# A change to a kernel

A Trainium2 kernel in Tile. Each change is traced through the code before it is run; then its result is given, and at the end why.

## The inputs

From the reference program:

~~~python
D_MODEL = 1024
BATCH = 1
SEQ = 512
DEPTH = 1
CHUNK = 64
Q_BLOCK = 128
NORM_EPS = 1e-5
POOL_WIDTH = D_MODEL // 2
POOL_WINDOWS = (2, 4, 8, 16)
POOL_GROUPS = len(POOL_WINDOWS)
POOL_GROUP_DIM = POOL_WIDTH // POOL_GROUPS
DIFF_HEADS = 4
DIFF_HEAD_DIM = 64
DIFF_V_DIM = 2 * DIFF_HEAD_DIM
DIFF_WIDTH = DIFF_HEADS * DIFF_V_DIM
QK_WIDTH = DIFF_HEADS * 2 * DIFF_HEAD_DIM
MIX_WIDTH = POOL_WIDTH + DIFF_WIDTH
IN_WIDTH = POOL_WIDTH + 2 * QK_WIDTH + DIFF_WIDTH
ROT_DIM = DIFF_HEAD_DIM // 4
ROPE_THETA = 500000.0
MEM_LEN = 256
X_HEADS = 4
X_HEAD_DIM = D_MODEL // X_HEADS
N_EXPERTS = 32
TOP_K = 4
D_EXPERT = D_MODEL
SWIGLU_ALPHA = 1.702
SWIGLU_LIMIT = 7.0
EXPERT_BLOCK = 128
HEAD_DIM = 64
RWKV_HEADS = 12
RWKV_WIDTH = RWKV_HEADS * HEAD_DIM
DECAY_LORA = 64
ICLR_LORA = 64
GATE_LORA = 128
ATTN_GROUPS = ((128, 1), (512, 4), (2048, 16))
HEADS_PER_GROUP = 4
ATTN_HEADS = HEADS_PER_GROUP * len(ATTN_GROUPS)
ATTN_WIDTH = ATTN_HEADS * HEAD_DIM
ATTN_BLOCK = 128
def setup_inputs(seed=0):
    out = dict(first_inputs(seed))
    for name, value in second_inputs(seed + 1).items():
        if name != "x":
            out[name + "_2"] = value
    return out
def setup_inputs(seed=0):
    import zlib
    import numpy as np
    out = dict(_drawn_inputs(seed))
    spreads = {}
    factors = {'lambda_k2': 5.774,
     'xattn_norm_g': 8.0,
     'mem_norm_g': 6.171,
     'b_gu': 32.221,
     'b_down': 35.615,
     'g_post_mix_2': 3.784,
     'w2_2': 8.0,
     'lnx_w_2': 4.282,
     'lnx_b_2': 8.0,
     'g_pre_ffn_2': 2.891,
     'g_post_ffn_2': 3.934,
     'ffn_norm_g': 4.378,
     'b_router': 6.622}
    for name, (base, spread) in spreads.items():
        noise = np.random.default_rng([zlib.crc32(name.encode()), seed]).standard_normal(out[name].shape)
        drawn = base * np.exp(spread * noise) if base else spread * noise
        out[name] = __import__('jax').numpy.asarray(drawn.astype(out[name].dtype))
    for name, factor in factors.items():
        out[name] = (out[name] * factor).astype(out[name].dtype)
    return out
~~~

## The kernel

This version passes the check below. Parts that the changes do not touch are left out, as marked.

~~~python
import math
from contextlib import ExitStack
import ml_dtypes
import numpy as np
import concourse.bass as bass
import concourse.tile as tile
from concourse import mybir
from concourse.masks import make_identity
F32 = mybir.dt.float32
F32R = mybir.dt.float32r
BF16 = mybir.dt.bfloat16
I32 = mybir.dt.int32
# ... lines 13 to 17 left out
DRAM = bass.MemoryType.DRAM
S = 512
D = 1024
NT = 4
KD = 8
M = 256
E = 32
# ... lines 25 to 55 left out
def _consts():
# ... lines 57 to 65 left out
    cnt = np.stack([1.0 / np.minimum(np.arange(1, 17), w).astype(np.float32) for w in (2, 4, 8, 16)])
# ... lines 67 to 174 left out
def run(gen):
    for _ in gen:
        pass
class K:
    def __init__(self, tc, I, out, ctx):
        self.tc, self.nc, self.I, self.out, self.ctx = tc, tc.nc, I, out, ctx
        self.const = ctx.enter_context(tc.tile_pool(name="const", bufs=1))
        self.res = ctx.enter_context(tc.tile_pool(name="res", bufs=1))
        self.vecs = self.const.tile([128, NVEC], F32, name="vecs")
        self.ident = self.const.tile([128, 128], F32, name="ident")
        self.ones = self.const.tile([128, 512], F32, name="ones")
        self.xres = self.res.tile([128, NT, D], F32, name="xres")
        self.psp = ctx.enter_context(tc.tile_pool(name="psp", bufs=8, space=PSUM))
        self.dp = ctx.enter_context(tc.tile_pool(name="dp", bufs=1, space=DRAM))
# ... lines 189 to 191 left out
    def pool(self, c, name, **kw):
        return c.enter_context(self.tc.tile_pool(name=name, bufs=1, reuse_waits="tile", **kw))
# ... lines 194 to 198 left out
    def t(self, name, dt=F32, n=512):
        return self.tp.tile([128, 512], dt, tag="t", name=name, bufs=self.b_t)[:, :n]
    def bank(self):
        return self.psp.tile([128, 512], F32, tag="ps", name="ps")
    def small(self, name, shape, dt=F32, bufs=2):
        return self.mp.tile(shape, dt, tag=name, name=name, bufs=bufs)
    def load_consts(self):
        nc = self.nc
        for tt in range(NT):
# ... lines 208 to 211 left out
        self.mhalf = self.const.tile([128, NT], F32, name="mhalf")
# ... lines 213 to 226 left out
        hi = self.wp.tile([128, self.wide], F32R, tag="whi", name="whi", bufs=self.b_hl)
        lo = self.wp.tile([128, self.wide], F32R, tag="wlo", name="wlo", bufs=self.b_hl)
# ... lines 229 to 231 left out
    def weights(self, aps, n=None, ahead=1):
        q, i = [], 0
        for j in range(len(aps)):
            while i < len(aps) and i <= j + ahead:
                q.append(self.weight(aps[i], n))
                i += 1
            if self.bg is not None:
                self.bg(1.0)
            yield q.pop(0)
    def after(self, f):
        self.later.append(f)
    def run_later(self):
        fs, self.later = self.later, []
        for f in fs:
            f()
    def start(self, gen):
        self.active.append(gen)
        self.advance(gen)
# ... lines 250 to 254 left out
    def step(self):
        for gen in list(self.active):
            self.advance(gen)
    def drain(self):
        while self.active:
            self.step()
# ... lines 261 to 264 left out
        nc.tensor.matmul(ps, ah, bh, start=first, stop=False)
        nc.tensor.matmul(ps, ah, bl, start=False, stop=False)
        nc.tensor.matmul(ps, al, bh, start=False, stop=last)
# ... lines 268 to 270 left out
        for hi, lo in self.weights(wchunks, n, ahead):
# ... lines 272 to 282 left out
    def gemm_N(self, wchunks, x, ntt, evac, n=512, kk=2, tail=1, ahead=1):
        nc = self.nc
        pss = [self.bank() for _ in range(ntt)]
        nch = len(wchunks)
        held = []
        def part(c, hi, lo, tt):
            ts = slice(tt * 128, tt * 128 + 128)
# ... lines 290 to 294 left out
        for c, (hi, lo) in enumerate(self.weights(wchunks, kk * n, ahead)):
# ... lines 296 to 302 left out
        for tt in range(ntt):
# ... lines 304 to 309 left out
    def split(self, hi, lo, src, scale=None):
# ... lines 311 to 317 left out
    def square(self, ss, i, x):
        junk = self.small("junk", [128, 512], BF16, 1)
        self.nc.scalar.activation(out=junk, in_=x, func=AF.Square, accum_out=ss[:, i:i + 1])
    def sums(self):
        return self.small("ss", [128, 2], F32, 8)
# ... lines 323 to 329 left out
    def norm(self, xs, tt, eps, ev, ss=None):
        if ss is None:
            ss = self.sums()
# ... lines 333 to 337 left out
    def scale(self, r):
        dg = self.t("dg", n=128)
        self.nc.vector.tensor_scalar_mul(out=dg, in0=self.ident, scalar1=r)
        return dg
    def turn(self, terms, tt, ev):
        pss = []
        for kq in range(2):
            ps = self.bank()
            for k in range(4):
                c = slice(k * 128, k * 128 + 128)
                for i, (xs, dg) in enumerate(terms):
                    self.nc.tensor.matmul(ps[:, c], xs[kq][:, c], dg, start=i == 0, stop=i == len(terms) - 1)
            pss.append(ps)
        yield
        yield from ev(tt, pss)
    def halves(self, pool, nt, tag="h"):
        hi = [pool.tile([128, 4, nt * 128], F32R, tag=tag, name="hh", bufs=4) for _ in range(2)]
        lo = [pool.tile([128, 4, nt * 128], F32R, tag=tag, name="hl", bufs=4) for _ in range(2)]
        return hi, lo, (lambda k: hi[k // 4][:, k % 4, :], lambda k: lo[k // 4][:, k % 4, :])
    def evac_norm(self, hi, lo, a, b=None):
        nc = self.nc
        def f(tt, pss):
            ts = slice(tt * 128, tt * 128 + 128)
# ... lines 361 to 373 left out
    def x_half(self, tt, hf):
        return self.xres[:, tt, hf * 512:(hf + 1) * 512]
    def x_halves(self, tt):
        return [self.x_half(tt, hf) for hf in range(2)]
    def add_res(self, tt, ps, c0, n=512):
        x = self.xres[:, tt, c0:c0 + n]
        self.nc.vector.tensor_tensor(out=x, in0=x, in1=ps, op=ALU.add)
    def phase1(self):
        nc, tc, I = self.nc, self.tc, self.I
# ... lines 383 to 388 left out
        hi, lo, h = self.halves(hp, NT)
        ev = self.evac_norm(hi, lo, self.vec("attn_norm_g", 0, 8))
        for tt in range(NT):
            self.start(self.norm(self.x_halves(tt), tt, 1e-5, ev))
            self.step()
        self.drain()
        memt = []
        for tt in range(2):
# ... lines 397 to 401 left out
        def pool_evac(g, ps):
# ... lines 403 to 421 left out
            def product():
                ps2 = self.bank()
                nc.tensor.matmul(ps2, wpool[:, g * 128:(g + 1) * 128], mx, start=True, stop=True)
                mixh[g], mixl[g] = self.t("mixh", F32R), self.t("mixl", F32R)
                self.split(mixh[g], mixl[g], ps2, self.vec("pool_scale", g))
# ... lines 427 to 458 left out
        for tt in range(2):
            ss = self.sums()
# ... lines 461 to 469 left out
        at = lambda name, n=512: ap.tile([128, 512], F32, tag="at", name=name, bufs=16)[:, :n]
# ... lines 471 to 483 left out
        ev = self.evac_norm(mhi, mlo, self.vec("mem_norm_g", 0, 8))
        for tt in range(2):
            self.start(self.turn([(memn[tt], self.ident)], tt, ev))
        self.drain()
# ... lines 488 to 513 left out
        def scores(hh, qb):
            n = (qb + 1) * 128
            es, rs = [], []
# ... lines 517 to 546 left out
        def values(hh, aT):
            po = self.bank()
            ss = p.tile([128, NT], F32, tag="dss", name="dss", bufs=2)
# ... lines 550 to 572 left out
        ss = [self.sums() for _ in range(NT)]
        def first(tt, ps):
# ... lines 575 to 597 left out
        hi, lo, h = self.halves(hp, NT)
        ev = self.evac_norm(hi, lo, self.vec("xattn_norm_g", 0, 8))
        def last(tt, ps):
# ... lines 601 to 604 left out
        self.drain()
# ... lines 606 to 630 left out
    def phase2(self, cx, ox, c3, h):
        nc, I = self.nc, self.I
# ... lines 633 to 696 left out
        run(self.gemm_N([I["w_co"][1, c] for c in range(4)], o, NT, lambda tt, ps: self.start(self.route(tt, ps)), tail=3))
        self.drain()
        cx.close()
        self.route_end()
    def route_begin(self):
        nc, I = self.nc, self.I
        self.r = r = {}
        self.cx = ExitStack()
        xp = self.pool(self.cx, "xg", side="right")
        self.xg = [xp.tile([128, D], F32, name=f"xg{j}") for j in range(3)]
# ... lines 707 to 710 left out
        self.cr = ExitStack()
# ... lines 712 to 716 left out
        nc.vector.tensor_tensor(out=wr, in0=wr, in1=self.vec("ffn_norm_g", 0, 8).unsqueeze(2).to_broadcast([128, 8, E]), op=ALU.mult)
        r["wr"] = wr
        r["br"] = p.tile([128, E], F32, name="br")
        nc.scalar.dma_start(out=r["br"], in_=I["b_router"][0].partition_broadcast(128))
        r["bd"] = p.tile([32, D], F32, name="bd")
        nc.scalar.dma_start(out=r["bd"], in_=I["b_down"])
        r["gb"] = [self.t("gb") for _ in range(2)]
        for hf in range(2):
            nc.scalar.dma_start(out=r["gb"][hf], in_=I["rows"][0, hf * 512:(hf + 1) * 512].partition_broadcast(128))
# ... lines 726 to 728 left out
        r["list"] = None
        self.h3d = self.dp.tile([S, D], F32, name="h3d")
        self.gov = self.const.tile([128, NT, E], F32, name="gov")
        self.cmax_i = self.const.tile([128, 1], I32, name="cmax_i")
        self.tok_i = self.const.tile([128, E], I32, name="tok_i")
        self.tok_f = self.const.tile([128, E], F32, name="tok_f")
        self.gate = self.const.tile([128, E], F32, name="gate")
    def route(self, tt, ps):
        nc, tc = self.nc, self.tc
        p, r = self.rp, self.r
        self.add_res(tt, ps, 512)
        x = self.xres[:, tt, :]
        ss = self.sums()
        for hf in range(2):
            self.square(ss, hf, self.x_half(tt, hf))
        rs = self.rstd(ss, 1e-5)
        yield
        xT = [self.t("rxT") for _ in range(2)]
        for kq in range(2):
            ps = self.bank()
            for k in range(4):
                c = (kq * 4 + k) * 128
                nc.tensor.transpose(ps[:, k * 128:(k + 1) * 128], x[:, c:c + 128], self.ident)
            if kq:
                nc.scalar.copy(xT[kq], ps)
            else:
                nc.vector.tensor_copy(xT[kq], ps)
        yield
        pl = self.bank()[:, :E]
        for k in range(KD):
            nc.tensor.matmul(pl, xT[k // 4][:, (k % 4) * 128:(k % 4) * 128 + 128], r["wr"][:, k, :], start=k == 0, stop=k == KD - 1)
        for hf in range(2):
            h3 = self.t("h3")
            nc.vector.scalar_tensor_tensor(out=h3, in0=self.x_half(tt, hf), scalar=rs, in1=r["gb"][hf],
                                           op0=ALU.mult, op1=ALU.mult)
            nc.sync.dma_start(out=self.h3d[tt * 128:(tt + 1) * 128, hf * 512:(hf + 1) * 512], in_=h3)
        yield
        lg = p.tile([128, E], F32, tag="lg", name="lg", bufs=2)
        nc.vector.scalar_tensor_tensor(out=lg, in0=pl, scalar=rs, in1=r["br"], op0=ALU.mult, op1=ALU.add)
# ... lines 768 to 774 left out
        oneh = V[:, :, 2, :]
        nc.vector.tensor_tensor(out=oneh, in0=self.iota[:, :E].unsqueeze(1).to_broadcast([128, 4, E]),
                                in1=ef.unsqueeze(2).to_broadcast([128, 4, E]), op=ALU.is_equal)
        nc.vector.tensor_reduce(out=mask, in_=oneh.rearrange("p k e -> p e k"), axis=AX.X, op=ALU.add)
# ... lines 779 to 782 left out
        nc.scalar.activation(out=gt, in_=top[:, 0:4], func=AF.Exp, bias=gs, accum_out=gsum)
# ... lines 784 to 786 left out
        for t2 in range(tt):
            nc.tensor.matmul(pr, self.ones[:, 0:128], r["mask"][:, t2], start=False, stop=t2 == tt - 1)
        nc.vector.reciprocal(out=gsum, in_=gsum)
        nc.vector.tensor_scalar_mul(out=gt, in0=gt, scalar1=gsum)
        nc.vector.tensor_scalar_mul(out=V[:, :, 0, :], in0=oneh, scalar1=r["tokid"][:, tt:tt + 1])
        nc.vector.tensor_tensor(out=V[:, :, 1, :], in0=oneh, in1=gt.unsqueeze(2).to_broadcast([128, 4, E]), op=ALU.mult)
        yield
        tmk = p.tile([128, 4, E], F32, tag="tmk", name="tmk", bufs=2)
        nc.vector.tensor_tensor(out=tmk, in0=oneh, in1=pr.unsqueeze(1).to_broadcast([128, 4, E]), op=ALU.mult)
        nc.vector.tensor_reduce(out=rk, in_=tmk, axis=AX.X, op=ALU.add)
        sl = self.t("slots")
        nc.vector.tensor_tensor(out=sl.rearrange("p (k s) -> p k s", k=4), in0=self.iota[:, :128].unsqueeze(1).to_broadcast([128, 4, 128]),
                                in1=rk.unsqueeze(2).to_broadcast([128, 4, 128]), op=ALU.is_equal)
        yield
        if r["list"] is None:
            r["list"] = self.bank()
        pl = r["list"][:, :3 * E]
# ... lines 804 to 806 left out
    def route_end(self):
# ... lines 808 to 810 left out
        pl = r["list"]
# ... lines 812 to 817 left out
        self.gather(0)
        self.gather(1)
    def gather(self, e):
        self.nc.gpsimd.indirect_dma_start(
            out=self.xg[e % 3], out_offset=None, in_=self.h3d[:, :],
            in_offset=bass.IndirectOffsetOnAxis(ap=self.tok_i[:, e:e + 1], axis=0),
            bounds_check=S - 1, oob_is_err=False)
    def route_rest(self):
# ... lines 826 to 828 left out
        for tt in range(NT):
            nc.tensor.matmul(pc, self.ones[:, 0:128], r["mask"][:, tt], start=tt == 0, stop=tt == NT - 1)
        cmax = p.tile([128, 1], F32, name="cmax")
        nc.vector.tensor_reduce(out=cmax, in_=pc, axis=AX.X, op=ALU.max)
        nc.vector.tensor_copy(self.cmax_i, cmax)
# ... lines 834 to 837 left out
        for tt in range(NT):
            nc.vector.tensor_reduce(out=gd[:, tt], in_=G[:, tt].rearrange("p k e -> p e k"), axis=AX.X, op=ALU.add)
        pt = self.bank()
        for tt in range(NT):
            nc.tensor.transpose(pt[0:E, tt * 128:(tt + 1) * 128], gd[:, tt], self.ident)
        gT = self.t("gT")[0:E]
        nc.scalar.copy(gT, pt[0:E])
        for tt in range(NT):
            nc.vector.tensor_tensor(out=G[:, tt], in0=G[:, tt], in1=ovm[:, tt].unsqueeze(2).to_broadcast([128, 4, E]), op=ALU.mult)
            nc.vector.tensor_reduce(out=self.gov[:, tt], in_=G[:, tt].rearrange("p k e -> p e k"), axis=AX.X, op=ALU.add)
        for tt in range(NT):
            for hf in range(2):
                ps = self.bank()
                nc.tensor.matmul(ps, gT[:, tt * 128:(tt + 1) * 128], r["bd"][:, hf * 512:hf * 512 + 512], start=True, stop=True)
                self.add_res(tt, ps, hf * 512)
        self.cr.close()
    def ada(self):
        nc, I = self.nc, self.I
        p = self.mp
        c2 = p.tile([128, KD], F32, name="c2")
        nc.scalar.dma_start(out=c2, in_=I["c2"])
        cs = p.tile([128, KD], F32, name="cs")
        nc.scalar.activation(out=cs, in_=c2, func=AF.Silu)
        self.mod = self.const.tile([128, 48], F32, name="mod")
        self.gg = [[self.const.tile([128, 512], F32, name=f"gg{a}{b}") for b in range(2)] for a in range(2)]
        return self.ada_steps(cs)
    def ada_steps(self, cs):
        nc, I = self.nc, self.I
        p = self.mp
        for cc in range(6):
            acc = p.tile([128, 1024], F32, tag="acc", name="acc", bufs=1)
            for k in range(KD):
# ... lines 870 to 873 left out
                else:
                    nc.scalar.mul(raw, raw, cs[:, k:k + 1])
# ... lines 876 to 878 left out
            for j in range(8):
                nc.tensor.matmul(ps[:, j:j + 1], acc[:, j * 128:(j + 1) * 128], self.ones[:, 0:1], start=True, stop=True)
            nc.vector.tensor_tensor(out=self.mod[:, cc * 8:(cc + 1) * 8], in0=ps[:, 0:8], in1=self.vec("b_ada_2", cc * 8, 8), op=ALU.add)
            if cc % 3 == 2:
                a = cc // 3
                for hf in range(2):
                    br = self.t("brow")[0:1]
                    c0 = cc * 1024 + hf * 512
                    nc.scalar.dma_start(out=br, in_=I["b_ada"][:, c0:c0 + 512])
                    ps = self.bank()
                    nc.tensor.matmul(ps, self.ones[:, 0:128], acc[:, hf * 512:hf * 512 + 512], start=True, stop=False)
                    nc.tensor.matmul(ps, self.ones[0:1, 0:128], br, start=False, stop=True)
                    gp = self.t("gp")
                    nc.scalar.dma_start(out=gp, in_=I["rows"][2 + a, hf * 512:(hf + 1) * 512].partition_broadcast(128))
                    nc.vector.tensor_tensor(out=self.gg[a][hf], in0=ps, in1=gp, op=ALU.mult)
            yield 1.0
    def stage_a(self):
        with ExitStack() as c:
            self.pools(c, "A", 28, 4, 3)
            self.bg = Fill(self.ada())
            self.phase2(*self.phase1())
# ... lines 900 to 964 stand in the diff
        for c in range(4):
            cs = slice(c * 512, c * 512 + 512)
            raw = self.t("braw")
            for r0 in (0, 32):
                nc.scalar.dma_start(out=raw[r0:r0 + 32], in_=I["b_gu"][:, cs])
            nc.scalar.copy(bhl[:, cs], raw[0:64])
            nc.gpsimd.tensor_tensor(out=bhl[32:64, cs], in0=raw[32:64], in1=bhl[32:64, cs], op=ALU.subtract)
        sel = xp.tile([64, E], F32R, name="bsel")
        nc.vector.tensor_tensor(out=sel[0:32], in0=self.ident[0:32, 0:32], in1=self.ident[0:32, 32:64], op=ALU.add)
        nc.vector.tensor_tensor(out=sel[32:64], in0=self.ident[32:64, 32:64], in1=self.ident[32:64, 0:32], op=ALU.add)
        self.bhl, self.bsel = bhl, sel
    def bias_mm(self, ps, e, c0):
        self.nc.tensor.matmul(ps, self.bsel[:, e:e + 1].to_broadcast([64, 128]), self.bhl[:, c0:c0 + 512],
                              start=False, stop=True)
    def phase4(self):
        nc, tc, I = self.nc, self.tc, self.I
        p = self.mp
        def xT(e):
            x = self.xg[e % 3]
            hi = [self.t("xTh", F32R) for _ in range(2)]
            lo = [self.t("xTl", F32R) for _ in range(2)]
            for b in range(2):
                ps = self.bank()
                for k in range(4):
# ... lines 989 to 996 stand in the diff
                    kk = 2 * c + k
                    xs = slice((kk % 4) * 128, (kk % 4) * 128 + 128)
                    a = (x[0][kk // 4][:, xs], x[1][kk // 4][:, xs])
                    for g, ps in enumerate(pss):
                        nc.tensor.matmul(ps, a[0], hi[:, k, g], start=kk == 0, stop=False)
                        nc.tensor.matmul(ps, a[0], lo[:, k, g], start=False, stop=False)
# ... lines 1003 to 1011 stand in the diff
            nc.vector.tensor_scalar_min(out=g_, in0=pss[0], scalar1=7.0)
            nc.vector.tensor_scalar(out=u_, in0=pss[1], scalar1=7.0, scalar2=-7.0, op0=ALU.min, op1=ALU.max)
            nc.scalar.activation(out=g_, in_=g_, func=AF.Silu, scale=1.702)
            nc.vector.scalar_tensor_tensor(out=h, in0=u_, scalar=1.0, in1=g_, op0=ALU.add, op1=ALU.mult)
            return h
        def hT(h):
            hi, lo = self.t("hTh", F32R), self.t("hTl", F32R)
            ps = self.bank()
            for k in range(4):
# ... lines 1021 to 1029 stand in the diff
            for g in range(2):
                hi, lo = self.t("yh", F32R), self.t("yl", F32R)
                gate = self.gate[:, e:e + 1]
                if e == E - 1:
                    self.split(hi, lo, py[g], gate)
                else:
                    y = self.t("y")
                    nc.scalar.activation(out=y, in_=py[g], func=AF.Copy, scale=gate)
                    nc.scalar.copy(hi, y)
# ... lines 1039 to 1091 stand in the diff
        nc.vector.scalar_tensor_tensor(out=a, in0=self.mod[:, scale * 8:scale * 8 + 8], scalar=1.0, in1=self.vec(gname, 0, 8),
# ... lines 1093 to 1131 stand in the diff
        DP = self.dp
        t4 = lambda name: sp.tile([128, 1024], F32, tag="t4", name=name, bufs=self.b_t4)
        self.dAM = DP.tile([8, 128, 12, 64], F32, name="dAM")
        self.dMR = DP.tile([8, 128, 12, 64], F32, name="dMR")
        self.dBK = DP.tile([8, 128, 6, 128], F32, name="dBK")
        self.dV = DP.tile([8, 128, 6, 128], F32, name="dV")
        self.dR = DP.tile([8, 128, 6, 64], F32, name="dR")
        self.dN = DP.tile([12, 8, 64, 64], F32, name="dN")
        self.dG = DP.tile([6, 128, 512], F32, name="dG")
        self.dBV = DP.tile([6, 128, 512], F32, name="dBV")
        strict, incl = self.cst(sp, "strict"), self.cst(sp, "incl")
# ... lines 1143 to 1163 left out
        def shift_evac(j, ps):
            f = order[j]
            t = self.t("sh")
            nc.scalar.activation(out=t, in_=ps, func=AF.Copy, scale=omu[:, f:f + 1])
# ... lines 1168 to 1170 left out
        gemm = Fill(self.gemm_T([I["w_sh"][j] for j in range(20)], h, KD, S, shift_evac))
# ... lines 1172 to 1176 left out
        def take(f):
            used.append(f)
            return P.pop(f)
# ... lines 1180 to 1183 left out
        nc.scalar.activation(out=pg, in_=pg, func=AF.Tanh, scale=0.5)
        nc.vector.tensor_scalar(out=pg, in0=pg, scalar1=0.5, scalar2=0.5, op0=ALU.mult, op1=ALU.add)
        W = {}
        def lora(q):
            fs = slice(q * 128, q * 128 + 128)
            ps = self.bank()
            nc.tensor.matmul(ps, wa2[0:64, fs], wa[0:64], start=True, stop=True)
            w = self.t("w")
            nc.scalar.activation(out=w, in_=ps, func=AF.Tanh, bias=hw0[:, q:q + 1], scale=0.5)
            ps = self.bank()
            nc.tensor.matmul(ps, wa2[64:128, fs], wa[64:128], start=True, stop=True)
            a = self.t("a")
            nc.scalar.activation(out=a, in_=ps, func=AF.Tanh, bias=ha0[:, q:q + 1], scale=0.5)
            ps = self.bank()
            nc.tensor.matmul(ps, g2[:, fs], pg, start=True, stop=True)
            gt = self.t("gt")
            nc.scalar.copy(gt, ps)
            nc.sync.dma_start(out=self.dG[q], in_=gt)
            nc.vector.tensor_scalar(out=a, in0=a, scalar1=0.5, scalar2=0.5, op0=ALU.mult, op1=ALU.add)
            nc.scalar.activation(out=w, in_=w, func=AF.Exp, scale=cdec, bias=bdec)
# ... lines 1204 to 1209 left out
            nc.vector.tensor_copy(self.PC[:, q, :].unsqueeze(2), P3[:, :, 63:64])
# ... lines 1211 to 1227 left out
        def operands(q, kk):
            a, Pc, iP = W.pop(q)
# ... lines 1230 to 1243 left out
            for h2 in range(2):
                r = slice(64 * h2, 64 * h2 + 64)
# ... lines 1246 to 1264 left out
        def tokens(q, src, dst):
            nat = t4("nat")
            for b in range(2):
                ps = self.bank()
                for c in range(4):
                    cc = (b * 4 + c) * 128
                    nc.tensor.transpose(ps[:, c * 128:(c + 1) * 128], src[:, cc:cc + 128], self.ident)
                nc.scalar.copy(nat[:, b * 512:(b + 1) * 512], ps)
            nc.sync.dma_start(out=dst[:, :, q, :].rearrange("c p t -> p c t"), in_=nat.rearrange("p (c t) -> p c t", c=8))
        def products(q, AR, BK):
# ... lines 1275 to 1279 left out
            for h2 in range(2):
                own = slice(64 * h2, 64 * h2 + 64)
                oth = slice(64 - 64 * h2, 128 - 64 * h2)
                nc.gpsimd.tensor_copy(AM4[own, :, h2], AR4[own, :, 0, :])
                for b in range(2):
# ... lines 1285 to 1290 left out
                    cs = slice(b * 4, b * 4 + 4)
                    bc = lambda m, r: m[r].unsqueeze(1).to_broadcast([m[r].shape[0], 4, 64])
                    nc.vector.tensor_tensor(out=MR4[:, cs, h2], in0=p4[:, :, 1, :], in1=bc(incl, slice(0, 128)), op=ALU.mult)
                    nc.vector.tensor_tensor(out=AM4[oth, cs, h2], in0=p4[oth, :, 0, :], in1=bc(strict, oth), op=ALU.mult)
                    nc.vector.tensor_tensor(out=NT3[own, cs], in0=p4[own, :, 0, :], in1=bc(strict, own), op=ALU.mult)
            for h2 in range(2):
                own = slice(64 * h2, 64 * h2 + 64)
                nc.sync.dma_start(out=self.dN[2 * q + h2].rearrange("c s t -> s c t"), in_=NT3[own])
            for src, dst in ((MR4, self.dMR), (AM4, self.dAM)):
                nc.sync.dma_start(out=dst[:, :, 2 * q:2 * q + 2, :].rearrange("c p h t -> p c h t"), in_=src)
        lora(0)
        prev = None
        for q in range(7):
# ... lines 1304 to 1306 left out
            if prev is not None:
# ... lines 1308 to 1313 left out
            if prev is not None:
# ... lines 1315 to 1324 left out
    def rwkv_inverse(self, sp):
        nc = self.nc
        DP = self.dp
# ... lines 1328 to 1332 left out
        for b in range(2):
# ... lines 1334 to 1337 left out
            for t in range(1, 32):
                prv = pr[:, :t * t].rearrange("p (s u) -> p s u", s=t)
                nc.vector.tensor_tensor(out=prv, in0=U[:, 0:t, 0:t],
                                        in1=Nt[:, 0:t, t].unsqueeze(1).to_broadcast([96, t, t]), op=ALU.mult)
# ... lines 1342 to 1392 left out
    def rwkv_chain(self, sp):
# ... lines 1394 to 1397 left out
        ch = lambda name: sp.tile([128, 768], F32, tag="ch", name=name, bufs=8)
# ... lines 1399 to 1412 left out
        for c in range(8):
# ... lines 1414 to 1446 left out
            half, cc = c // 4, c % 4
# ... lines 1448 to 1453 left out
    def rwkv_out(self, half):
        nc = self.nc
        hs = slice(half * 256, half * 256 + 256)
# ... lines 1457 to 1469 left out
        ps = self.bank()
        for d in range(3):
            nc.tensor.matmul(ps[0:6], self.ind[:, 6 * d:6 * d + 6], ld[d][2], start=d == 0, stop=d == 2)
        rs = self.t("ors")[0:6]
# ... lines 1474 to 1487 left out
        nc, I = self.nc, self.I
# ... lines 1489 to 1508 left out
        nc, I = self.nc, self.I
# ... lines 1510 to 1518 left out
    def attn(self, sp, ap):
# ... lines 1520 to 1562 left out
        def values(j, pT):
# ... lines 1564 to 1568 left out
            for g in range(2):
                hd = 4 * (g + 1) + j
# ... lines 1571 to 1582 left out
        def step(j, b):
            if s2:
                jb, *a = s2.pop()
                pe.setdefault(jb, []).append(weigh(*a))
            if s1:
                jb, *a = s1.pop()
                s2.append((jb, *exps(*a)))
            if b < 4 and j < 4:
                s1.append((j, *scores(j, b)))
# ... lines 1592 to 1613 left out
    def post_norm(self, tt, y0, ps, gg, ss, out=None):
# ... lines 1615 to 1620 left out
        for hf, y in enumerate((y0, y1)):
# ... lines 1622 to 1626 left out
    def stage_p(self):
        nc, tc, I = self.nc, self.tc, self.I
# ... lines 1629 to 1632 left out
        ch = ExitStack()
        hp = self.pool(ch, "hP", side="right")
        hi, lo, h = self.halves(hp, NT)
# ... lines 1636 to 1693 left out
        with ExitStack() as c2:
# ... lines 1695 to 1699 left out
            for q in range(6):
                for half in range(2):
                    hs = slice(half * 256, half * 256 + 256)
# ... lines 1703 to 1714 left out
            ys, ss = {}, [self.sums() for _ in range(NT)]
            m = (lambda k: mh[k], lambda k: ml[k])
            def first(tt, ps):
# ... lines 1718 to 1723 left out
            ev = self.evac_norm(hi, lo, a, b)
            def last(tt, ps):
# ... lines 1726 to 1728 left out
            self.drain()
        c.close()
        return cf, h
    def stage_f(self, cf, h):
        nc, I = self.nc, self.I
        with ExitStack() as c:
# ... lines 1735 to 1746 left out
            ys, ss = {}, [self.sums() for _ in range(NT)]
# ... lines 1748 to 1756 left out
            for j in range(2):
                parts.clear()
                def last(tt, ps, j=j):
# ... lines 1760 to 1764 left out
            self.drain()
# ... lines 1766 to 1776 left out
    arrays, I = {}, {}
# ... lines 1778 to 1780 left out
        I[name] = nc.dram_tensor("in_" + name, a.shape, mybir.dt.from_np(a.dtype), kind="ExternalInput").ap()
# ... lines 1782 to 1786 left out
~~~

## The check

Each version is built for the chip and then run in the instruction-level simulator with its race detector on. The run must end, and the outputs must be finite and agree with the reference within bounds. A version can fail by a data race, a semaphore race, a deadlock, NaN or inf, wrong values, a read of memory that it has not written, or a refusal by the build. The simulator fills memory that was never written with NaN and refuses most reads of bytes that still belong to an earlier tile. Tile gives a tile its slot at its first write; tiles of one tag take their slots in the order in which the code first writes them, while other ready work may be reordered; a deadlock over slots is found when the kernel is built.

## Change 1, to the kernel above

~~~diff
--- before.py
+++ after.py
@@ -900,65 +900,66 @@
             self.bg.flush()
             self.bg = None
             self.route_rest()
-    def overflow(self):
+    def overflow(self, cnt):
         nc, tc, I = self.nc, self.tc, self.I
-        cnt = nc.values_load(self.cmax_i[0:1, 0:1], min_val=0, max_val=S)
-        with tc.If(cnt > 128):
-            with ExitStack() as c:
-                p = c.enter_context(tc.tile_pool(name="ov", bufs=1))
-                xT = p.tile([128, KD, S], F32, name="ovx")
+        xd = self.dp.tile([KD, 128, S], F32, name="ovx")
+        hd = self.dp.tile([KD, 128, S], F32, name="ovh")
+        with tc.If(cnt > 128), ExitStack() as c:
+            p = self.pool(c, "ov")
+            new = lambda name: p.tile([128, 512], F32, tag="ov", name=name, bufs=13)
+            for tt in range(NT):
+                for b in range(2):
+                    x, xT = new("ovr"), new("ovt")
+                    nc.sync.dma_start(out=x, in_=self.h3d[tt * 128:(tt + 1) * 128, b * 512:b * 512 + 512])
+                    ps = self.bank()
+                    for k in range(4):
+                        nc.tensor.transpose(ps[:, k * 128:(k + 1) * 128], x[:, k * 128:(k + 1) * 128], self.ident)
+                    nc.scalar.copy(xT, ps)
+                    nc.sync.dma_start(out=xd[b * 4:b * 4 + 4, :, tt * 128:(tt + 1) * 128].rearrange("k p t -> p k t"),
+                                      in_=xT.rearrange("p (k t) -> p k t", k=4))
+            with tc.For_i(0, E, 1) as e:
+                g = p.tile([128, NT], F32, name="ovg")
+                nc.vector.tensor_copy(g.unsqueeze(2), self.gov[:, :, bass.ds(e, 1)])
+                def product(src, x, bias=None):
+                    pss = [[self.bank() for _ in range(2)] for _ in range(NT)]
+                    for k in range(KD):
+                        xk = new("ovk")
+                        nc.sync.dma_start(out=xk, in_=x[k])
+                        for j in range(2):
+                            w = new("ovw")
+                            c = (k % 2) * 1024 + j * 512
+                            nc.sync.dma_start(out=w, in_=src(k // 2)[:, c:c + 512])
+                            for tt in range(NT):
+                                nc.tensor.matmul(pss[tt][j], xk[:, tt * 128:(tt + 1) * 128], w, start=k == 0,
+                                                 stop=bias is None and k == KD - 1)
+                    for j in range(2 if bias is not None else 0):
+                        br = new("ovb")[0:1]
+                        nc.sync.dma_start(out=br, in_=I["b_gu"][bass.ds(e, 1), bias + j * 512:bias + j * 512 + 512])
+                        for tt in range(NT):
+                            nc.tensor.matmul(pss[tt][j], self.ones[0:1, 0:128], br, start=False, stop=True)
+                    return pss
+                for half in range(2):
+                    pss = product(lambda c: I["w_gu"][bass.ds(e, 1), half, c].squeeze(0), xd, half * 1024)
+                    hs = []
+                    for tt in range(NT):
+                        a, u, hb = new("ova"), new("ovu"), new("ovhb")
+                        nc.vector.tensor_scalar_min(out=a, in0=pss[tt][0], scalar1=7.0)
+                        nc.vector.tensor_scalar(out=u, in0=pss[tt][1], scalar1=7.0, scalar2=-7.0, op0=ALU.min, op1=ALU.max)
+                        nc.scalar.activation(out=a, in_=a, func=AF.Silu, scale=1.702)
+                        nc.vector.scalar_tensor_tensor(out=hb, in0=u, scalar=1.0, in1=a, op0=ALU.add, op1=ALU.mult)
+                        hs.append(hb)
+                    for k in range(4):
+                        ps = self.bank()
+                        for tt in range(NT):
+                            nc.tensor.transpose(ps[:, tt * 128:(tt + 1) * 128], hs[tt][:, k * 128:(k + 1) * 128], self.ident)
+                        hT = new("ovhT")
+                        nc.scalar.mul(hT, ps, 1.0 / 1.702)
+                        nc.sync.dma_start(out=hd[half * 4 + k], in_=hT)
+                pss = product(lambda c: I["w_down"][bass.ds(e, 1), c].squeeze(0), hd)
                 for tt in range(NT):
-                    xr = p.tile([128, D], F32, tag="ovr", name="ovr", bufs=1)
-                    nc.sync.dma_start(out=xr, in_=self.h3d[tt * 128:(tt + 1) * 128, :])
-                    for b in range(2):
-                        ps = self.bank()
-                        for k in range(4):
-                            nc.tensor.transpose(ps[:, k * 128:(k + 1) * 128], xr[:, (b * 4 + k) * 128:(b * 4 + k + 1) * 128], self.ident)
-                        nc.scalar.copy(xT[:, b * 4:b * 4 + 4, tt * 128:(tt + 1) * 128], ps.rearrange("p (k t) -> p k t", k=4))
-                with tc.For_i(0, E, 1) as e:
-                    hT = p.tile([128, KD, S], F32, name="ovh")
-                    g = p.tile([128, NT], F32, name="ovg")
-                    nc.vector.tensor_copy(g.unsqueeze(2), self.gov[:, :, bass.ds(e, 1)])
-                    br = p.tile([1, 2 * D], F32, name="ovb")
-                    nc.sync.dma_start(out=br, in_=I["b_gu"][bass.ds(e, 1), :])
-                    def product(src, nch, x, c0=None):
-                        pss = [[self.bank() for _ in range(2)] for _ in range(NT)]
-                        for ch in range(nch):
-                            w = p.tile([128, 2048], F32, tag="ovw", name="ovw", bufs=2)
-                            nc.sync.dma_start(out=w, in_=src(ch))
-                            w4 = w.rearrange("p (k g c) -> p k g c", k=2, g=2)
-                            for k in range(2):
-                                for tt in range(NT):
-                                    for j in range(2):
-                                        nc.tensor.matmul(pss[tt][j], x[:, 2 * ch + k, tt * 128:(tt + 1) * 128], w4[:, k, j],
-                                                         start=ch == 0 and k == 0, stop=c0 is None and ch == nch - 1 and k == 1)
-                        for tt in range(NT if c0 is not None else 0):
-                            for j in range(2):
-                                nc.tensor.matmul(pss[tt][j], self.ones[0:1, 0:128], br[:, c0 + j * 512:c0 + j * 512 + 512],
-                                                 start=False, stop=True)
-                        return pss
-                    for half in range(2):
-                        pss = product(lambda ch: I["w_gu"][bass.ds(e, 1), half, ch].squeeze(0), 4, xT, half * 1024)
-                        hs = []
-                        for tt in range(NT):
-                            a = p.tile([128, 512], F32, tag="ova", name="ova", bufs=2)
-                            u = p.tile([128, 512], F32, tag="ovu", name="ovu", bufs=2)
-                            nc.vector.tensor_scalar_min(out=a, in0=pss[tt][0], scalar1=7.0)
-                            nc.vector.tensor_scalar(out=u, in0=pss[tt][1], scalar1=7.0, scalar2=-7.0, op0=ALU.min, op1=ALU.max)
-                            nc.scalar.activation(out=a, in_=a, func=AF.Silu, scale=1.702)
-                            hb = p.tile([128, 512], F32, tag="ovhb", name="ovhb", bufs=4)
-                            nc.vector.scalar_tensor_tensor(out=hb, in0=u, scalar=1.0, in1=a, op0=ALU.add, op1=ALU.mult)
-                            hs.append(hb)
-                        for k in range(4):
-                            ps = self.bank()
-                            for tt in range(NT):
-                                nc.tensor.transpose(ps[:, tt * 128:(tt + 1) * 128], hs[tt][:, k * 128:(k + 1) * 128], self.ident)
-                            nc.scalar.mul(hT[:, half * 4 + k, :], ps, 1.0 / 1.702)
-                    pss = product(lambda ch: I["w_down"][bass.ds(e, 1), ch].squeeze(0), 4, hT)
-                    for tt in range(NT):
-                        for j in range(2):
-                            x = self.x_half(tt, j)
-                            nc.vector.scalar_tensor_tensor(out=x, in0=pss[tt][j], scalar=g[:, tt:tt + 1], in1=x, op0=ALU.mult, op1=ALU.add)
+                    for j in range(2):
+                        x = self.x_half(tt, j)
+                        nc.vector.scalar_tensor_tensor(out=x, in0=pss[tt][j], scalar=g[:, tt:tt + 1], in1=x, op0=ALU.mult, op1=ALU.add)
     def moe_bias(self, xp):
         nc, I = self.nc, self.I
         bhl = xp.tile([64, 2 * D], F32R, name="bhl")
@@ -989,8 +990,8 @@
                     nc.tensor.transpose(ps[:, k * 128:(k + 1) * 128], x[:, (b * 4 + k) * 128:(b * 4 + k + 1) * 128], self.ident)
                 self.split(hi[b], lo[b], ps)
             return hi, lo
-        def product(pss, chunks, x, last=False):
-            for c, (hi, lo) in enumerate(self.weights(chunks)):
+        def product(pss, weights, x, last=False):
+            for c, (hi, lo) in enumerate(weights):
                 hi = hi.rearrange("p (k g c) -> p k g c", k=2, g=2)
                 lo = lo.rearrange("p (k g c) -> p k g c", k=2, g=2)
                 for k in range(2):
@@ -1003,9 +1004,11 @@
                     for g, ps in enumerate(pss):
                         nc.tensor.matmul(ps, a[1], hi[:, k, g], start=False, stop=last and kk == 7)
                 self.step()
+                if c == 1:
+                    self.run_later()
         def gu(e, x, half):
             pss = [self.bank(), self.bank()]
-            product(pss, [I["w_gu"][e, half, c] for c in range(4)], x)
+            product(pss, self.weights([I["w_gu"][e, half, c] for c in range(4)]), x)
             for g, ps in enumerate(pss):
                 self.bias_mm(ps, e, half * 1024 + g * 512)
             g_, u_, h = self.t("g_"), self.t("u_"), self.t("hb")
@@ -1021,9 +1024,10 @@
                 nc.tensor.transpose(ps[:, k * 128:(k + 1) * 128], h[:, k * 128:(k + 1) * 128], self.ident)
             self.split(hi, lo, ps, 1.0 / 1.702)
             return hi, lo
-        def down(e, hts):
+        def down(e, hts, w=None):
             py = [self.bank(), self.bank()]
-            product(py, [I["w_down"][e, c] for c in range(4)], list(zip(*hts)), True)
+            w = w or self.weights([I["w_down"][e, c] for c in range(4)])
+            product(py, w, list(zip(*hts)), True)
             oneh = self.t("oneh", F32R)
             nc.vector.tensor_scalar(out=oneh, in0=self.iota, scalar1=self.tok_f[:, e:e + 1], scalar2=None, op0=ALU.is_equal)
             ys = []
@@ -1039,53 +1043,77 @@
                     nc.gpsimd.tensor_tensor(out=lo, in0=y, in1=hi, op=ALU.subtract)
                 ys.append((hi, lo))
             return oneh, ys
-        def spread(rows, last=False):
+        def to_tokens(ps, rows, tt, g, start=True):
+            for i, (oneh, ys) in enumerate(rows):
+                for k in range(2):
+                    nc.tensor.matmul(ps, oneh[:, tt * 128:tt * 128 + 128], ys[g][k], start=start and i == 0 and k == 0,
+                                     stop=i == len(rows) - 1 and k == 1)
+        def spread(rows):
             yield
             for tt in range(NT):
-                ts = slice(tt * 128, tt * 128 + 128)
                 for g in range(2):
-                    ps = self.bank()
-                    for i, (oneh, ys) in enumerate(rows):
-                        for k in range(2):
-                            nc.tensor.matmul(ps, oneh[:, ts], ys[g][k], start=i == 0 and k == 0,
-                                             stop=i == len(rows) - 1 and k == 1)
-                    if last:
-                        self.add_res(tt, ps, g * 512)
-                    else:
-                        t = self.t("yt")
-                        nc.scalar.copy(t, ps)
-                        x = self.x_half(tt, g)
-                        nc.gpsimd.tensor_tensor(out=x, in0=x, in1=t, op=ALU.add)
+                    ps, t = self.bank(), self.t("yt")
+                    to_tokens(ps, rows, tt, g)
+                    nc.scalar.copy(t, ps)
+                    x = self.x_half(tt, g)
+                    nc.gpsimd.tensor_tensor(out=x, in0=x, in1=t, op=ALU.add)
                     yield
+        def last_rows(rows):
+            gb = [self.t("fgb") for _ in range(2)]
+            for g in range(2):
+                nc.scalar.dma_start(out=gb[g], in_=I["rows"][1, g * 512:g * 512 + 512].partition_broadcast(128))
+            yield
+            for tt in range(NT):
+                ss = self.fs[:, 4 * tt:4 * tt + 4]
+                for g in range(2):
+                    ps, x = self.bank(), self.x_half(tt, g)
+                    nc.tensor.matmul(ps, self.ident, x, start=True, stop=False)
+                    to_tokens(ps, rows, tt, g, False)
+                    self.square(ss, g, ps)
+                    nc.vector.tensor_tensor(out=x, in0=ps, in1=gb[g], op=ALU.mult)
+                for g in range(2):
+                    self.square(ss, 2 + g, self.x_half(tt, g))
+            yield
+        self.fs = self.const.tile([128, 4 * NT], F32, name="fs")
+        cnt = None
         xs = {0: xT(0)}
         h0, rows = {}, []
-        for e in range(E + 1):
-            if e < E:
-                hA = gu(e, xs[e], 0)
+        for e in range(E):
+            hA = gu(e, xs[e], 0)
+            if e == 0:
+                cnt = nc.values_load(self.cmax_i[0:1, 0:1], min_val=0, max_val=S)
             if e > 0:
                 ht = [hT(t) for t in h0.pop(e - 1)]
-            if e < E:
-                hB = gu(e, xs.pop(e), 1)
-                h0[e] = (hA, hB)
-                if e + 2 < E:
-                    self.gather(e + 2)
-                if e + 1 < E:
-                    xs[e + 1] = xT(e + 1)
+            hB = gu(e, xs.pop(e), 1)
+            h0[e] = (hA, hB)
+            if e + 2 < E:
+                self.gather(e + 2)
+            if e + 1 < E:
+                xs[e + 1] = xT(e + 1)
             if e > 0:
+                if e == E - 1:
+                    last = []
+                    self.after(lambda: last.extend(hT(t) for t in h0.pop(e)))
                 rows.append(down(e - 1, ht))
-                if len(rows) == 2 or e == E:
-                    self.start(spread(rows, e == E))
+                if len(rows) == 2 or e == E - 1:
+                    self.start(spread(rows))
                     rows = []
-            if e == E - 1 and rows:
-                self.start(spread(rows))
-                rows = []
+        w = self.weights([I["w_down"][E - 1, c] for c in range(4)], ahead=2)
+        first = next(w)
         self.drain()
+        self.overflow(cnt)
+        def again():
+            yield first
+            yield from w
+        g = last_rows(rows)
+        next(g)
+        rows.append(down(E - 1, last, again()))
+        run(g)
     def stage_m(self):
         with ExitStack() as c:
             self.pools(c, "M", 24, 4, 3, 2048)
             self.phase4()
         self.cx.close()
-        self.overflow()
     def mod_cols(self, gname, shift, scale):
         nc = self.nc
         a = self.small("modA", [128, KD], F32, 2)
@@ -1093,39 +1121,25 @@
                                        op0=ALU.add, op1=ALU.mult)
         return a, self.mod[:, shift * 8:shift * 8 + 8]
     def combine(self, ev):
-        nc, I = self.nc, self.I
-        with ExitStack() as c:
-            cp = self.pool(c, "comb")
-            gb = cp.tile([128, D], F32, name="fgb")
-            nc.scalar.dma_start(out=gb, in_=I["rows"][1, :].partition_broadcast(128))
-            def chain(tt):
-                x = self.x_halves(tt)
-                ss = [self.sums() for _ in range(2)]
-                for hf in range(2):
-                    self.square(ss[0], hf, x[hf])
-                    nc.vector.tensor_tensor(out=x[hf], in0=x[hf], in1=gb[:, hf * 512:hf * 512 + 512], op=ALU.mult)
-                yield
-                for hf in range(2):
-                    self.square(ss[1], hf, x[hf])
-                m = cp.tile([128, 2], F32, tag="m", name="m", bufs=NT)
-                r = cp.tile([128, 2], F32, tag="r", name="r", bufs=NT)
-                for i in range(2):
-                    nc.gpsimd.tensor_scalar(out=m[:, i:i + 1], in0=ss[i][:, 0:1], scalar1=ss[i][:, 1:2], scalar2=1.0 / D,
-                                            op0=ALU.add, op1=ALU.mult)
-                nc.gpsimd.tensor_scalar_add(out=m[:, 0:1], in0=m[:, 0:1], scalar1=1e-5)
-                nc.gpsimd.tensor_scalar(out=m[:, 1:2], in0=m[:, 0:1], scalar1=1e-6, scalar2=m[:, 1:2], op0=ALU.mult, op1=ALU.add)
-                nc.gpsimd.tensor_tensor(out=r[:, 1:2], in0=m[:, 1:2], in1=self.mhalf[:, 0:1], op=ALU.pow)
-                rs.append((m, r))
-                yield
-                yield from self.turn([(x, self.scale(r[:, 1:2]))], tt, ev)
-            rs = []
-            for tt in range(NT):
-                self.start(chain(tt))
-                self.step()
-            self.drain()
-            for tt, (m, r) in enumerate(rs):
-                nc.gpsimd.tensor_tensor(out=r[:, 0:1], in0=m[:, 0:1], in1=self.mhalf[:, 0:1], op=ALU.pow)
-                nc.gpsimd.tensor_scalar_mul(out=self.xres[:, tt, :], in0=self.xres[:, tt, :], scalar1=r[:, 0:1])
+        nc = self.nc
+        s = self.fs.rearrange("p (t i h) -> p t i h", t=NT, i=2)
+        m = self.small("fm", [128, NT, 2], F32, 1)
+        r = self.small("fr", [128, NT, 2], F32, 1)
+        def chain(tt):
+            for i in range(2):
+                nc.gpsimd.tensor_scalar(out=m[:, tt, i:i + 1], in0=s[:, tt, i, 0:1], scalar1=s[:, tt, i, 1:2], scalar2=1.0 / D,
+                                        op0=ALU.add, op1=ALU.mult)
+            nc.gpsimd.tensor_scalar_add(out=m[:, tt, 0:1], in0=m[:, tt, 0:1], scalar1=1e-5)
+            nc.gpsimd.tensor_scalar(out=m[:, tt, 1:2], in0=m[:, tt, 0:1], scalar1=1e-6, scalar2=m[:, tt, 1:2], op0=ALU.mult, op1=ALU.add)
+            nc.gpsimd.tensor_tensor(out=r[:, tt, 1:2], in0=m[:, tt, 1:2], in1=self.mhalf[:, 0:1], op=ALU.pow)
+            yield
+            yield from self.turn([(self.x_halves(tt), self.scale(r[:, tt, 1:2]))], tt, ev)
+        for tt in range(NT):
+            self.start(chain(tt))
+        self.drain()
+        nc.gpsimd.tensor_tensor(out=r[:, :, 0], in0=m[:, :, 0], in1=self.mhalf, op=ALU.pow)
+        for tt in range(NT):
+            nc.gpsimd.tensor_scalar_mul(out=self.xres[:, tt, :], in0=self.xres[:, tt, :], scalar1=r[:, tt, 0:1])
     def rwkv_prep(self, h, sp, fill):
         nc, tc, I = self.nc, self.tc, self.I
         p = self.mp
~~~

### Trace

1. The hunks, in order.
   - `overflow(self, cnt)`: takes the count. The SBUF `ovx`/`ovh` become DRAM tiles `xd`, `hd` `[8,128,512]`. One tag `ov` of 13 slots replaces the separate tags. Weights come in 512-column pieces, the bias per half.
   - phase4 `product`: takes a weight iterator and calls `run_later` at c == 1. `down` takes an optional `w`.
   - `spread` loses `last`. `to_tokens` and `last_rows` are new, and so is `self.fs` `[128,16]` in `const`.
   - The expert loop is cut to range(32). `values_load` moves to e == 0, the hT of expert 31 goes through `after`, and `overflow` sits before the last `down`.
   - `stage_m`: `overflow` no longer runs after the M pools close.
   - `combine`: reads sums from `self.fs`; `fm`, `fr` come from `mp`; the chains start without a step between them.

2. Overflow, transposed input. For tt=0, b=0, `x` holds tokens 0..127, columns 0..511, and four transposes fill one bank as [column in block, k*128+token]. The write goes to `xd[b * 4:b * 4 + 4, :, tt * 128:(tt + 1) * 128].rearrange("k p t -> p k t")` from `xT` viewed as p,k,t. Shapes are [128,4,128] on both sides, and the SBUF side steps partitions in dim 0 only. For tt=3, b=1 it reaches xd[4:8, :, 384:512]. All of xd is written before the loop.

3. Overflow, weights. The old view was `(k g c)` with k=2, g=2. The new `c = (k % 2) * 1024 + j * 512` with `src(k // 2)` gives k=0: 0/512 of chunk 0; k=5: 1024/1536 of chunk 2; k=7: 1024/1536 of chunk 3. These are the same columns. Does the local `c` spoil the ExitStack `c`? It is assigned inside `product`, so it is local, and the lambda has its own. The outer stack is untouched.

4. Overflow, accumulation. Eight banks `pss[tt][j]`, each with `start=k == 0`. The bias matmul has `start=False, stop=True` and runs for both j and all tt. With one group per bank, no other group's start clears its bits. Bias columns are half*1024 + j*512, as before. Are eight banks free? `self.drain()` comes before `overflow`, `last` holds only SBUF tiles, and `first` is weights, so no bank stays live.

5. Overflow, tag `ov`. The tiles held longest are the four `hb`, with one `a` and one `u` in work: 6 of 13. In the transposes there are 4 `hb` plus `ovhT`. In `product` `xk` lives for two `w`. Every release depends only on instructions already written, so no slot cycle arises.

6. Overflow, DRAM. `hd[half * 4 + k]` is written for 0..3 and 4..7, then `product(..., hd)` reads hd[0..7] in the same trip. The Trainium skill (DMA page) says two DMAs on one queue are not ordered and a completion wait is needed. `hd` and `xd` are pool tiles, whose read-after-write dependencies are tracked and given semaphores, as `self.h3d` is. The next trip's overwrite comes after the full back-edge barrier. Declaring `hd` outside the loop does not matter to its bytes: each trip writes before it reads.

7. Where `overflow` now stands: inside the M pools with `xg` still open. New SBUF is 13 × 2 KiB = 26 KiB beside 24 × 2 KiB of `t`, the weight tags, `xres` 16 KiB, `xg` 12 KiB and `bhl` 8 KiB. The other constants and the order of the pool arguments are left out, so the total cannot be formed. It remains a risk of refusal.

8. `cnt`. `cmax_i` is written in `route_rest`, before stage M; `values_load` at e == 0 reads it later, and nothing writes it afterwards. The value is held in registers until `tc.If(cnt > 128)`. No rewrite is printed.

9. `run_later` in `product`. Which closure runs? At e=31, `self.after(lambda: last.extend(hT(t) for t in h0.pop(e)))` precedes `down(30, ht)`. At c == 1 of that product it runs with phase4's e = 31, because `down`'s own parameter `e` is another scope. h0[31] was set just before. `last` gets two (hi, lo) pairs, the form that `zip(*hts)` expects. Earlier trips find the list empty, unless stage A left something there. The printed lines show no such leftover.

10. Tag `t` at e=31, 24 slots. Rows 28, 29 started at e=30: one advance at start, then 8 pieces over the 4+4 steps of the two `gu`. So the last piece is issued before `down(30)`. There: ht 4, h0[31] 2, then last 4, oneh 1, ys 4, y up to 2, which is 17. Banks: py 2 plus hT's 1. It fits.

11. Row pairing. Downs 0..30 are 31 rows: 15 pairs, then row 30 alone by `or e == E - 1`. Row 31 comes last. `rows = []` follows, and `last_rows(rows)` keeps the same list that `rows.append(down(E - 1, last, again()))` fills before `run(g)`. No row is lost or doubled.

12. Weight prefetch. `ahead=2`: `next(w)` loads chunks 0, 1, 2 and returns 0. `again` yields it; then w at j=1 loads chunk 3 after chunk 0's matmuls are written. At most three pairs are live before that, and chunk 3 can reuse chunk 0's slot if only three exist. Order 0,1,2,3 is kept. The `w or` test sees a generator, which is true.

13. `last_rows`. `nc.tensor.matmul(ps, self.ident, x, start=True, stop=False)` gives identity times x, F32 with F32. Then `to_tokens(..., False)` has all starts false and stop on the final k=1. The bits set by the first matmul make the rest add over all 512 columns. Seeding through the PE is what the Trainium skill (PSUM page) asks for. F32 and F32R matmuls share the fp32 accumulator; each has matching operands. The page names no ban.

14. Readers of that bank: ScalarE `self.square(ss, g, ps)` and VectorE `in0=ps`. The Trainium skill says two engines reading one bank quadrant collide; the tile framework serializes same-bank pairs within a tensor, so it closes. Writing `x` waits for the matmul that read x. VectorE has one PSUM input, which is legal.

15. `fs` index: 4*tt + g for the sums of x, 4*tt + 2 + g for the sums of x*gb. `"p (t i h) -> p t i h"` with i=2 reads tt, i, h at 4tt+2i+h, so they match. All 16 columns are written in `last_rows`; `const` outlives stage M. Overflow has already been added to xres before these squares, so the sums cover it.

16. `combine`. Formulas match: m0 = mean + 1e-5, m1 = 1e-6*m0 + mean2. GpSimd touches SBUF only. `in1=self.mhalf` has shape [128,4] like `r[:, :, 0]`. Its fill is in left-out lines; it is allocated `[128, NT]`, and whether columns 1..3 are filled is not printed.

17. Banks in `combine`. Four chains stop at their first yield. The drain's first round writes `turn` for all four: 8 banks. The second round runs `ev`, which takes `pss`. If `ev` asked for a bank before releasing its own, 8 would be too few. Its body is left out in part; it receives the data already in PSUM and writes halves, so its reads free the banks. No ninth tile is shown. The final scaling of xres follows `self.drain()`, and its write-after-read is tracked.

18. Weighing. No printed line gives a wrong index, an unwritten read or a cycle. What is left is SBUF space for 26 KiB more inside stage M, the exactly full PSUM in `combine`, and the DRAM tiles first written inside the conditional. The riskiest new access is the read of `hd` inside the loop, closed by the tracked dependency on `nc.sync.dma_start(out=hd[half * 4 + k], in_=hT)`. The forecast is a pass, with a refusal over space as the main alternative.

Verdict before the run: it passes the check (chance of passing: 75 in 100).

### Result

The version passed the check.

## Why change 1 passed

A near version deadlocked:

~~~text
DeadlockException: Deadlock detected!
Tile whi_14924 (needed by I-14926, InstTensorCopy from kernel.py::229) is waiting for a slot of tag 'whi' (without tag= or offset=, a tile's tag is its name) of pool 'wpM' (bufs=3); all of that tag's slots are held by whi_14175, whi_14181, whi_14187.
Tile ovr_14242 (needed by I-14241, BassTileConditionalBlock from kernel.py::907) is waiting for a slot of tag 't' of pool 'tpM' (bufs=24); only 4 of that tag's slots are held (by hTh_14111, hTh_14120, hTl_14112, hTl_14121), but this control-flow block can't start until as many are free as its body uses.
[cut]
~~~

From that version to this one (the hunks that bear on the fault; one other is left out):

~~~diff
--- before.py
+++ after.py
@@ -905,8 +905,10 @@
         xd = self.dp.tile([KD, 128, S], F32, name="ovx")
         hd = self.dp.tile([KD, 128, S], F32, name="ovh")
-        with tc.If(cnt > 128):
+        with tc.If(cnt > 128), ExitStack() as c:
+            p = self.pool(c, "ov")
+            new = lambda name: p.tile([128, 512], F32, tag="ov", name=name, bufs=13)
             for tt in range(NT):
                 for b in range(2):
-                    x, xT = self.t("ovr"), self.t("ovt")
+                    x, xT = new("ovr"), new("ovt")
                     nc.sync.dma_start(out=x, in_=self.h3d[tt * 128:(tt + 1) * 128, b * 512:b * 512 + 512])
                     ps = self.bank()
@@ -917,13 +919,13 @@
                                       in_=xT.rearrange("p (k t) -> p k t", k=4))
             with tc.For_i(0, E, 1) as e:
-                g = self.small("ovg", [128, NT], F32, 1)
+                g = p.tile([128, NT], F32, name="ovg")
                 nc.vector.tensor_copy(g.unsqueeze(2), self.gov[:, :, bass.ds(e, 1)])
                 def product(src, x, bias=None):
                     pss = [[self.bank() for _ in range(2)] for _ in range(NT)]
                     for k in range(KD):
-                        xk = self.t("ovk")
+                        xk = new("ovk")
                         nc.sync.dma_start(out=xk, in_=x[k])
                         for j in range(2):
-                            w = self.t("ovw")
+                            w = new("ovw")
                             c = (k % 2) * 1024 + j * 512
                             nc.sync.dma_start(out=w, in_=src(k // 2)[:, c:c + 512])
@@ -932,5 +934,5 @@
                                                  stop=bias is None and k == KD - 1)
                     for j in range(2 if bias is not None else 0):
-                        br = self.t("ovb")[0:1]
+                        br = new("ovb")[0:1]
                         nc.sync.dma_start(out=br, in_=I["b_gu"][bass.ds(e, 1), bias + j * 512:bias + j * 512 + 512])
                         for tt in range(NT):
@@ -941,5 +943,5 @@
                     hs = []
                     for tt in range(NT):
-                        a, u, hb = self.t("ova"), self.t("ovu"), self.t("ovhb")
+                        a, u, hb = new("ova"), new("ovu"), new("ovhb")
                         nc.vector.tensor_scalar_min(out=a, in0=pss[tt][0], scalar1=7.0)
                         nc.vector.tensor_scalar(out=u, in0=pss[tt][1], scalar1=7.0, scalar2=-7.0, op0=ALU.min, op1=ALU.max)
@@ -951,5 +953,5 @@
                         for tt in range(NT):
                             nc.tensor.transpose(ps[:, tt * 128:(tt + 1) * 128], hs[tt][:, k * 128:(k + 1) * 128], self.ident)
-                        hT = self.t("ovhT")
+                        hT = new("ovhT")
                         nc.scalar.mul(hT, ps, 1.0 / 1.702)
                         nc.sync.dma_start(out=hd[half * 4 + k], in_=hT)
~~~

The place most likely to break is the entry of the conditional block inside `phase4`. By then `last` holds the four `hTh`/`hTl` tiles of expert 31 in tag `t`. `next(w)` with `ahead=2` holds three `whi` tiles. Their readers are in `down(E - 1, last, again())`, written after `self.overflow(cnt)`.

The near version drew the block's tiles from `self.t`. Its message gives the rule: the block cannot start until as many slots are free as its body uses. Only 4 of 24 `t` slots were held, by `hTh_14111`, `hTh_14120`, `hTl_14112` and `hTl_14121`. These are likely the tiles of `last`. They free only after matmuls behind the block, so the block waits on its own successors. `whi_14924`, likely the fourth chunk, waits for a slot that those same matmuls release.

Here `p = self.pool(c, "ov")` and `new` with `bufs=13` give the body its own tag, and `ovg` moves to the same pool. Nothing outside holds a slot of it. The block still needs eight `ps` banks, and `self.drain()` before it, with only SBUF tiles carried across, leaves those obtainable.

On a chip. No chip run of this version is shown, and a pass in the simulator leaves that open.

The trace in hindsight. The forecast was right. Step 4 decided most: it asked what is still held when the block begins, but only for banks. Step 5 counted 6 of 13 slots inside the body and never asked which outside tiles share the body's tag, so the reason for a separate pool went unstated. Step 18 named the `hd` read as riskiest, while the near run points to block entry. The result settles the space doubt of step 7, the fit of steps 10 and 12, and the banks of step 17. Steps 7, 9, 16 and 17 leaned on left-out lines. Whether the simulated inputs take the branch `cnt > 128` is not shown, so the body's values may be not run.

To carry over. When a conditional block is moved between a tile's write and its last read, check each tag that the body uses: tiles held across the block must leave as many slots free as the body needs, or the body needs its own tag.
